# A change to a kernel

A Trainium2 kernel in Tile. Each change is traced through the code before it is run; then its result is given, and at the end why.

## The inputs

From the reference program:

~~~python
D_MODEL = 1024
BATCH = 1
SEQ = 1024
DEPTH = 2
N_MIXERS = 2
N_A_LAYERS = (DEPTH + N_MIXERS - 1) // N_MIXERS
N_B_LAYERS = DEPTH // N_MIXERS
SSM_EXPAND = 2
D_INNER = SSM_EXPAND * D_MODEL
HEAD_DIM = 64
N_HEADS = D_INNER // HEAD_DIM
N_GROUPS = 4
HEADS_PER_GROUP = N_HEADS // N_GROUPS
D_STATE = 128
SSM_CONV = 4
CONV_DIM = D_INNER + 2 * N_GROUPS * D_STATE
D_IN_PROJ = 2 * D_INNER + 2 * N_GROUPS * D_STATE + N_HEADS
CHUNK = 128
DT_MIN = 0.001
DT_MAX = 0.1
CONV_KERNEL = 31
D_FF = -(-8 * D_MODEL // (3 * 256)) * 256
EPS = 1e-5
kernel_name = "hybrid_ssd_conformer_trunk"
_drawn_inputs = setup_inputs
def setup_inputs(seed: int = 0) -> dict:
    key = jax.random.key(seed)
    ks = iter(jax.random.split(key, 40))
    def nrm(shape, scale):
        return jax.random.normal(next(ks), shape, jnp.float32) * scale
    na, nb = N_A_LAYERS, N_B_LAYERS
    x = nrm((BATCH, SEQ, D_MODEL), 1.0)
    u = jax.random.uniform(next(ks), (na, N_HEADS), jnp.float32)
    dt0 = jnp.exp(u * (math.log(DT_MAX) - math.log(DT_MIN)) + math.log(DT_MIN))
    dt0 = jnp.maximum(dt0, 1e-4)
    ssm_dt_bias = dt0 + jnp.log(-jnp.expm1(-dt0))
    ssm_a_log = jnp.log(jax.random.uniform(next(ks), (na, N_HEADS), jnp.float32, 1.0, 16.0))
    return {
        "x": x,
        "ssm_norm": 1.0 + nrm((na, D_MODEL), 0.05),
        "ssm_w_in": nrm((na, D_MODEL, D_IN_PROJ), D_MODEL ** -0.5),
        "ssm_conv_w": nrm((na, SSM_CONV, CONV_DIM), SSM_CONV ** -0.5),
        "ssm_conv_b": nrm((na, CONV_DIM), 0.02),
        "ssm_dt_bias": ssm_dt_bias,
        "ssm_a_log": ssm_a_log,
        "ssm_d": 1.0 + nrm((na, N_HEADS), 0.1),
        "ssm_gate_norm": 1.0 + nrm((na, D_INNER), 0.05),
        "ssm_w_out": nrm((na, D_INNER, D_MODEL), D_INNER ** -0.5),
        "cv_norm": 1.0 + nrm((nb, D_MODEL), 0.05),
        "cv_w_pw1": nrm((nb, D_MODEL, 2 * D_MODEL), D_MODEL ** -0.5),
        "cv_b_pw1": nrm((nb, 2 * D_MODEL), 0.02),
        "cv_dw_w": nrm((nb, CONV_KERNEL, D_MODEL), CONV_KERNEL ** -0.5),
        "cv_dw_b": nrm((nb, D_MODEL), 0.02),
        "cv_ln_g": 1.0 + nrm((nb, D_MODEL), 0.05),
        "cv_ln_b": nrm((nb, D_MODEL), 0.02),
        "cv_w_pw2": nrm((nb, D_MODEL, D_MODEL), D_MODEL ** -0.5),
        "cv_b_pw2": nrm((nb, D_MODEL), 0.02),
        "ffn_norm": 1.0 + nrm((DEPTH, D_MODEL), 0.05),
        "ffn_w_gate": nrm((DEPTH, D_MODEL, D_FF), D_MODEL ** -0.5),
        "ffn_w_up": nrm((DEPTH, D_MODEL, D_FF), D_MODEL ** -0.5),
        "ffn_w_down": nrm((DEPTH, D_FF, D_MODEL), D_FF ** -0.5),
        "final_norm": 1.0 + nrm((D_MODEL,), 0.05),
    }
def setup_inputs(seed=0):
    import zlib
    import numpy as np
    out = dict(_drawn_inputs(seed))
    spreads = {}
    factors = {'cv_norm': 2.73, 'cv_b_pw1': 6.642, 'cv_dw_b': 11.923, 'cv_ln_b': 7.398, 'cv_b_pw2': 4.492}
    for name, (base, spread) in spreads.items():
        noise = np.random.default_rng([zlib.crc32(name.encode()), seed]).standard_normal(out[name].shape)
        drawn = base * np.exp(spread * noise) if base else spread * noise
        out[name] = __import__('jax').numpy.asarray(drawn.astype(out[name].dtype))
    for name, factor in factors.items():
        out[name] = (out[name] * factor).astype(out[name].dtype)
    return out
~~~

## The kernel

This version passes the check below.

~~~python
from collections import deque
from contextlib import ExitStack
import concourse.bass as bass
import concourse.tile as tile
from concourse import mybir
from concourse.masks import make_identity
F32 = mybir.dt.float32
F32R = mybir.dt.float32r
AF = mybir.ActivationFunctionType
ALU = mybir.AluOpType
AX = mybir.AxisListType
PSUM = bass.MemoryType.PSUM
P = 128
L = 1024
D = 1024
T = 512
KD = D // P
NG = 4
NZ = T // P
DFF = 2816
NF = DFF // P
EPS = 1e-5
_PAR = [("ssm_norm", 8), ("conv_w", 96), ("conv_b", 24), ("gate", 16), ("dskip", 16),
        ("cv_norm", 8), ("b_pw1", 16), ("dw_w", 248), ("dw_b", 8), ("ln_g", 8), ("ln_b", 8),
        ("b_pw2", 8), ("ffn_norm", 16), ("final", 8), ("a_log", 32), ("dt_bias", 1)]
PAR_OFF = {}
_o = 0
for _n, _w in _PAR:
    PAR_OFF[_n] = _o
    _o += _w
PAR_N = _o
NBIG = 15
NSMALL = 6
AHEAD = 1
class Slots:
    def __init__(self, pool, prefix, n, shape):
        self.pool, self.prefix, self.shape = pool, prefix, shape
        self.free = deque(range(n))
        self.own = {}
        self.cnt = 0
    def new(self, name, dt=F32):
        i = self.free.popleft()
        self.cnt += 1
        t = self.pool.tile(self.shape, dt, tag=f"{self.prefix}{i}", name=f"{name}_{self.prefix}{self.cnt}")
        self.own[id(t)] = (i, t)
        return t
    def drop(self, *ts):
        for t in ts:
            i, _ = self.own.pop(id(t))
            self.free.append(i)
class Unit:
    def __init__(self, run, load=None):
        self.run, self.load = run, load
def weave(main, fill):
    out, n, m, j = [], len(main), len(fill), 0
    for i, f in enumerate(main):
        out.append(f)
        want = (i + 1) * m // n
        out += fill[j:want]
        j = want
    return out
class Trunk:
    def __init__(self, ctx, tc, io):
        self.tc, self.nc, self.io = tc, tc.nc, io
        self.cp = ctx.enter_context(tc.tile_pool(name="cp", bufs=1))
        self.wp = ctx.enter_context(tc.tile_pool(name="wp", bufs=1))
        self.ps = ctx.enter_context(tc.tile_pool(name="ps", bufs=4, space=PSUM))
        self.big = Slots(self.cp, "b", NBIG, [P, 4, T])
        self.small = Slots(self.cp, "s", NSMALL, [P, T])
        self.n = 0
        self.flip = 0
    def nm(self, s):
        self.n += 1
        return f"{s}_{self.n}"
    def bank(self, tag):
        return self.ps.tile([P, T], F32, tag=tag, name=self.nm(tag))
    def bank2(self):
        self.flip ^= 1
        return self.bank("mm" if self.flip else "ss")
    def consts(self):
        nc, cp = self.nc, self.cp
        self.par = cp.tile([P, PAR_N], F32, name="par")
        nc.sync.dma_start(self.par, self.io["par"])
        self.ident = cp.tile([P, P], F32, name="ident")
        make_identity(nc, self.ident)
        self.ones = cp.tile([P, P], F32, name="ones")
        nc.gpsimd.memset(self.ones, 1.0)
        self.avg = cp.tile([P, P], F32, name="avg")
        nc.gpsimd.memset(self.avg, 1.0 / D)
        self.le = cp.tile([P, P], F32, name="le")
        nc.gpsimd.affine_select(out=self.le, in_=self.ones, pattern=[[1, P]], compare_op=ALU.is_ge,
                                fill=0.0, base=0, channel_multiplier=-1)
        self.gt = cp.tile([P, P], F32, name="gt")
        nc.gpsimd.affine_select(out=self.gt, in_=self.ones, pattern=[[-1, P]], compare_op=ALU.is_gt,
                                fill=0.0, base=0, channel_multiplier=1)
        self.gtr = cp.tile([P, P], F32R, name="gtr")
        nc.vector.tensor_copy(self.gtr, self.gt)
        self.sel = cp.tile([8, 8, 64], F32R, name="sel")
        tmp = self.small.new("selo")
        selo = tmp[:8].rearrange("h (q c) -> h q c", c=64)
        nc.gpsimd.memset(selo, 1.0)
        nc.gpsimd.affine_select(out=selo, in_=selo, pattern=[[1, 8], [0, 64]], compare_op=ALU.is_equal,
                                fill=0.0, base=0, channel_multiplier=-1)
        nc.vector.tensor_copy(self.sel, selo)
        self.small.drop(tmp)
        self.cw = cp.tile([P, 120], F32, name="cw")
        o = PAR_OFF["conv_w"]
        nc.vector.tensor_scalar(self.cw, self.par[:, o:o + 120], 0.5, None, op0=ALU.mult)
        self.spare = cp.tile([P, 1], F32, name="spare")
        nc.gpsimd.memset(self.spare, 1.0)
        self.gh = cp.tile([P, 16], F32, name="gh")
        o = PAR_OFF["gate"]
        nc.vector.tensor_scalar(self.gh, self.par[:, o:o + 16], 0.5, None, op0=ALU.mult)
    def pcol(self, name, i, n=1):
        o = PAR_OFF[name] + i
        return self.par[:, o:o + n]
    def split(self, hi, lo, src):
        self.nc.scalar.activation(hi, src, AF.Copy)
        self.nc.vector.tensor_tensor(lo, src, hi.bitcast(F32), ALU.subtract)
    def weight(self, src, kk, cols=P):
        nc = self.nc
        st = self.wp.tile([P, 8, P], F32, tag="wst", bufs=2, name=self.nm("wst"))
        stv = st.rearrange("p k c -> p (k c)")[:, :kk * cols].rearrange("p (k c) -> p k c", c=cols)
        nc.sync.dma_start(stv, src)
        out = []
        for k0 in range(0, kk, 4):
            n = min(4, kk - k0)
            hi = self.wp.tile([P, 4, P], F32R, tag="whi", bufs=4, name=self.nm("whi"))
            lo = self.wp.tile([P, 4, P], F32R, tag="wlo", bufs=4, name=self.nm("wlo"))
            self.split(hi[:, :n, :cols], lo[:, :n, :cols], stv[:, k0:k0 + n])
            out += [(hi[:, k, :cols], lo[:, k, :cols]) for k in range(n)]
        return out
    def gemm(self, acc, w, rhs):
        n, tot = 0, 3 * len(w)
        for (wh, wl), (xh, xl) in zip(w, rhs):
            for a, b in ((wl, xh), (wh, xl), (wh, xh)):
                self.nc.tensor.matmul(acc, a, b, start=n == 0, stop=n == tot - 1)
                n += 1
    def sq_add(self, key, x):
        nc = self.nc
        if key not in self.sums:
            self.sums[key] = self.small.new("ssum")
            nc.scalar.activation(self.sums[key], x, AF.Square)
            return
        s = self.sums[key]
        q = self.small.new("sq")
        nc.scalar.activation(q, x, AF.Square)
        nc.vector.tensor_tensor(s, s, q, ALU.add)
        self.small.drop(q)
    def sqrt_table(self):
        self.nc.scalar.activation(self.spare, self.spare, AF.Sqrt)
    def rstd_a(self, key, n, tag="ss"):
        nc = self.nc
        s = self.sums.pop(key)
        st = self.bank(tag)
        for z in range(NZ):
            nc.tensor.matmul(st[:, z:z + 1], s[:, z * P:(z + 1) * P], self.ones[:, :1], start=True, stop=True)
        self.small.drop(s)
        w = self.cp.tile([P, 16], F32, tag="stat", bufs=3, name=self.nm("stat"))
        v, r, t = w[:, 0:4], w[:, 4:8], w[:, 8:12]
        nc.vector.tensor_scalar(v, st[:, :4], 1.0 / n, EPS, op0=ALU.mult, op1=ALU.add)
        nc.scalar.activation(r, v, AF.Sqrt)
        nc.vector.reciprocal(r, r)
        nc.vector.tensor_tensor(t, r, r, ALU.mult)
        nc.vector.tensor_tensor(t, t, v, ALU.mult)
        nc.vector.tensor_scalar(t, t, -0.5, 1.5, op0=ALU.mult, op1=ALU.add)
        nc.vector.tensor_tensor(r, r, t, ALU.mult)
        dg = self.small.new("dg")
        d3 = dg.rearrange("p (z l) -> p z l", l=P)
        nc.vector.tensor_tensor(d3, self.ident.unsqueeze(1).to_broadcast([P, NZ, P]),
                                r.unsqueeze(2).to_broadcast([P, NZ, P]), ALU.mult)
        return dg
    def rstd_b(self, dg, tag="ss"):
        bc = self.bank(tag)
        self.nc.tensor.matmul(bc, self.ones, dg, start=True, stop=True)
        self.small.drop(dg)
        return bc
    def hv(self, b):
        return [self.h[b][d // 4][:, d % 4] for d in range(KD)]
    def norm_u(self, b, gname, g0=0, keep=None):
        nc = self.nc
        st = {}
        def first():
            st["dg"] = self.rstd_a(("h", b), D)
        def second():
            bc = self.rstd_b(st["dg"])
            if keep is not None:
                nc.scalar.activation(keep, bc, AF.Copy)
            if b in self.UB:
                self.big.drop(*self.UB.pop(b))
            bigs, u = [], []
            for d in range(KD):
                if d % 4 == 0:
                    bigs += [self.big.new("uhi", F32R), self.big.new("ulo", F32R)]
                hi, lo = bigs[-2][:, d % 4], bigs[-1][:, d % 4]
                t = self.small.new("un")
                nc.vector.scalar_tensor_tensor(t, self.hv(b)[d], self.pcol(gname, g0 + d), bc,
                                               op0=ALU.mult, op1=ALU.mult)
                self.split(hi, lo, t)
                self.small.drop(t)
                u.append((hi, lo))
            self.U[b], self.UB[b] = u, bigs
        return [Unit(first), Unit(second)]
    def raw_u(self, b, gname):
        nc = self.nc
        bigs, u = [], []
        for d in range(KD):
            if d % 4 == 0:
                bigs += [self.big.new("rhi", F32R), self.big.new("rlo", F32R)]
            hi, lo = bigs[-2][:, d % 4], bigs[-1][:, d % 4]
            x, g = self.hv(b)[d], self.pcol(gname, d)
            nc.scalar.activation(hi, x, AF.Copy, scale=g)
            nc.vector.scalar_tensor_tensor(lo, x, g, hi.bitcast(F32), op0=ALU.mult, op1=ALU.subtract)
            self.sq_add(("h", b), x)
            u.append((hi, lo))
        return u, bigs
    def drop_u(self, b):
        return Unit(lambda: self.big.drop(*self.UB.pop(b)))
    def load_x(self, b):
        for q in range(2):
            t = self.cp.tile([P, 4, T], F32, name=f"h{b}{q}")
            self.h[b].append(t)
            for j in range(4):
                self.nc.sync.dma_start(t[:, j], self.io["xT"][4 * q + j, :, b * T:(b + 1) * T])
    def x_sums(self, b):
        for x in self.hv(b):
            self.sq_add(("h", b), x)
    def mixer_setup(self):
        nc = self.nc
        b = self.big
        self.c_am = b.new("am", F32R)
        self.c_em = b.new("em")
        self.c_xd = b.new("xd")
        self.c_H = b.new("H")
        self.c_bc = b.new("bct")
        self.c_ms = b.new("ms")
        self.mix_bigs = [self.c_am, self.c_em, self.c_xd, self.c_H, self.c_bc, self.c_ms]
        self.EM = [self.c_em[:, i] for i in range(3)]
        self.EB = [self.c_em[:, 3], self.c_ms[:, 3]]
        self.XDT = [self.c_xd[:, 0], self.c_xd[:, 1]]
        self.XDD = [self.c_xd[:, 2], self.c_xd[:, 3]]
        self.CBM, self.BTOK, self.HT = (self.c_ms[:, i] for i in range(3))
        self.nE = self.nA = 0
        self.carry = self.cp.tile([P, 24, 3], F32, name="carry")
        self.XS, self.SZ, self.YN = {}, {}, {}
    def dt_path(self, b, u=None, fac=None):
        st = {}
        def load():
            st["w"] = self.weight(self.io["w_dt"], 8, 32)
        def gemm():
            st["acc"] = self.bank("mm")
            self.gemm(st["acc"][:32], st["w"], u or self.U[b])
        return [Unit(gemm, load), Unit(lambda: self.dt_post(b, st["acc"], fac))]
    def dt_post(self, b, acc, fac):
        nc, cp = self.nc, self.cp
        raw = self.small.new("dtraw")
        o = PAR_OFF["dt_bias"]
        if fac is not None:
            nc.vector.tensor_tensor(raw[:32], acc[:32], fac[:32], ALU.mult)
            acc = raw
        nc.vector.tensor_scalar(raw[:32], acc[:32], self.par[:32, o:o + 1], None, op0=ALU.add)
        tp = self.bank("ss")
        for z in range(NZ):
            nc.tensor.transpose(tp[:, z * 32:(z + 1) * 32], raw[:32, z * P:(z + 1) * P], self.ident[:32, :32])
        self.small.drop(raw)
        k = cp.tile([P, 4, 128], F32, tag="dtk", name=self.nm("dtk"))
        sa, sb = self.small.new("dta"), self.small.new("dtb")
        ar = cp.tile([P, 2, 128], F32R, tag="dtr", name=self.nm("dtr"))
        dt, a, dd, et = (k[:, i] for i in range(4))
        v, m, e, t = (sa[:, 128 * i:128 * i + 128] for i in range(4))
        t2, p = (sb[:, 128 * i:128 * i + 128] for i in range(2))
        ts, tt, stt = nc.vector.tensor_scalar, nc.vector.tensor_tensor, nc.vector.scalar_tensor_tensor
        nc.vector.tensor_copy(v, tp[:, :128])
        ts(m, v, 0.0, None, op0=ALU.max)
        stt(e, m, -2.0, v, op0=ALU.mult, op1=ALU.add)
        nc.scalar.activation(e, e, AF.Exp)
        ts(t, e, 2.0, None, op0=ALU.add)
        nc.vector.reciprocal(t, t)
        tt(t, t, e, ALU.mult)
        tt(t2, t, t, ALU.mult)
        ts(p, t2, 1.0 / 15, None, op0=ALU.mult)
        for c in (13, 11, 9, 7, 5, 3):
            stt(p, p, 1.0 / c, t2, op0=ALU.add, op1=ALU.mult)
        stt(p, p, 1.0, t, op0=ALU.add, op1=ALU.mult)
        stt(dt, p, 2.0, m, op0=ALU.mult, op1=ALU.add)
        self.small.drop(sa, sb)
        ea = cp.tile([P, 32], F32, tag="ea", name=self.nm("ea"))
        nc.scalar.activation(ea, self.pcol("a_log", 0, 32), AF.Exp)
        stt(a.rearrange("p (z h) -> p z h", h=32), dt.rearrange("p (z h) -> p z h", h=32), -1.0,
            ea.unsqueeze(1).to_broadcast([P, NZ, 32]), op0=ALU.mult, op1=ALU.mult)
        nc.scalar.activation(ar[:, 0], a, AF.Copy)
        tt(ar[:, 1], a, ar[:, 0].bitcast(F32), ALU.subtract)
        q = self.bank("ss")
        nc.tensor.matmul(q[:, :128], self.gt, a, start=True, stop=True)
        nc.tensor.matmul(q[:, 128:256], self.ones, a, start=True, stop=True)
        nc.scalar.activation(dd, q[:, :128], AF.Exp)
        tt(dd, dd, dt, ALU.mult)
        nc.scalar.activation(et, q[:, 128:256], AF.Exp)
        z3 = lambda x: x.rearrange("p (z h) -> p z h", h=32)
        self.dt, self.a, self.dd, self.et = z3(dt), z3(a), z3(dd), z3(et)
        self.ah, self.al = z3(ar[:, 0].bitcast(F32)), z3(ar[:, 1].bitcast(F32))
    def conv4(self, b, c, acc, dst, fac=None):
        nc = self.nc
        raw = self.cp.tile([P, T + 3], F32, tag="raw", bufs=2, name=self.nm("raw"))
        if b == 0:
            nc.gpsimd.memset(raw[:, :3], 0.0)
        else:
            nc.gpsimd.tensor_copy(raw[:, :3], self.carry[:, c])
        if fac is None:
            nc.scalar.activation(raw[:, 3:], acc, AF.Copy)
        else:
            nc.vector.tensor_tensor(raw[:, 3:], acc, fac, ALU.mult)
        if b == 0:
            nc.gpsimd.tensor_copy(self.carry[:, c], raw[:, T:])
        v = self.small.new("v")
        w = lambda k: self.cw[:, 4 * c + k:4 * c + k + 1]
        nc.scalar.activation(v, raw[:, 3:], AF.Identity, scale=w(3), bias=self.cw[:, 96 + c:97 + c])
        for k in (2, 1, 0):
            nc.vector.scalar_tensor_tensor(v, raw[:, k:k + T], w(k), v, op0=ALU.mult, op1=ALU.add)
        nc.scalar.activation(dst, v, AF.Tanh)
        nc.vector.scalar_tensor_tensor(dst, dst, 1.0, v, op0=ALU.add, op1=ALU.mult)
        self.small.drop(v)
    def in_proj(self, i, u=None, fac=None):
        b, g = divmod(i, NG)
        par = i % 2
        W = {}
        def load(n):
            W[n] = self.weight(self.io["w_in"][10 * g + n], 8)
        def gemm(n):
            W["acc", n] = self.bank("mm")
            self.gemm(W["acc", n], W.pop(n), u if u and n < 2 else self.U[b])
        def run(n):
            if ("acc", n) not in W:
                gemm(n)
            acc = W.pop(("acc", n))
            if n < 2:
                self.conv4(b, 16 + 4 * n + g, acc, self.c_bc[:, 2 * n + par], fac)
            elif n < 6:
                if n == 2:
                    self.XS[i] = self.big.new("xs")
                self.conv4(b, 4 * g + n - 2, acc, self.XS[i][:, n - 2])
            else:
                if n == 6:
                    self.SZ[i] = self.big.new("sz")
                s = self.SZ[i][:, n - 6]
                self.nc.scalar.activation(s, acc, AF.Tanh, scale=0.5)
                self.nc.vector.scalar_tensor_tensor(s, s, 1.0, acc, op0=ALU.add, op1=ALU.mult)
        units = [Unit(lambda n=n: run(n), lambda n=n: load(n)) for n in range(10)]
        if u:
            return [Unit(lambda n=n: gemm(n), lambda n=n: load(n)) for n in range(2)], [
                Unit(lambda n=n: run(n)) for n in range(2)] + units[2:]
        return units
    def ssd(self, i):
        nc = self.nc
        b, g = divmod(i, NG)
        par = i % 2
        BT, CT = self.c_bc[:, par], self.c_bc[:, 2 + par]
        H = self.c_H[:, g]
        zs = lambda z: slice(z * P, (z + 1) * P)
        hs = slice(8 * g, 8 * g + 8)
        st = {}
        tt = nc.vector.tensor_tensor
        r4 = lambda x: x.rearrange("p (j l) -> p j l", l=P)
        r8 = lambda x: x.rearrange("p (h q) -> p h q", q=64)
        head = lambda x, z: x[:, z, hs].unsqueeze(2).to_broadcast([P, 8, 64])
        first = lambda z: b == 0 and z == 0
        last = lambda z: b == 1 and z == NZ - 1
        def prep():
            ac = self.bank("ss")
            for z in range(NZ):
                nc.tensor.matmul(ac[:8, zs(z)], self.a[:, z, hs], self.le, start=True, stop=True)
            ea = self.small.new("eacs")
            nc.scalar.activation(ea[:8], ac[:8], AF.Exp)
            er = self.cp.tile([8, 2, T], F32R, tag="er", name=self.nm("er"))
            self.split(er[:, 0], er[:, 1], ea[:8])
            self.small.drop(ea)
            st["er"] = er
            cb = self.bank("ss")
            for z in range(NZ):
                nc.tensor.matmul(cb[:, zs(z)], BT[:, zs(z)], CT[:, zs(z)], start=True, stop=True)
            tt(r4(self.CBM), r4(cb), self.le.unsqueeze(1).to_broadcast([P, NZ, P]), ALU.mult)
            bt = self.bank("ss")
            for z in range(NZ):
                nc.tensor.transpose(bt[:, zs(z)], BT[:, zs(z)], self.ident)
            nc.scalar.activation(self.BTOK, bt, AF.Copy)
        def A(z):
            for q in range(2):
                amh, aml = self.c_am[:, self.nA % 2], self.c_am[:, 2 + self.nA % 2]
                self.nA += 1
                h4 = slice(8 * g + 4 * q, 8 * g + 4 * q + 4)
                lb = self.le.unsqueeze(1).to_broadcast([P, 4, P])
                nc.gpsimd.tensor_tensor(r4(amh), lb, self.ah[:, z, h4].unsqueeze(2).to_broadcast([P, 4, P]), ALU.mult)
                tt(r4(aml), lb, self.al[:, z, h4].unsqueeze(2).to_broadcast([P, 4, P]), ALU.mult)
                st["am", z, q] = (amh, aml)
            xt = self.bank("ss")
            for j in range(4):
                nc.tensor.transpose(xt[:, zs(j)], self.XS[i][:, j, zs(z)], self.ident)
            tt(r8(self.XDT[z % 2]), r8(xt), head(self.dt, z), ALU.mult)
            if not last(z):
                tt(r8(self.XDD[z % 2]), r8(xt), head(self.dd, z), ALU.mult)
        def B(z):
            for q in range(2):
                amh, aml = st.pop(("am", z, q))
                sg = self.bank("ss")
                nc.tensor.matmul(sg, self.gtr, aml, start=True, stop=False)
                nc.tensor.matmul(sg, self.gtr, amh, start=False, stop=True)
                E = self.EM[self.nE % 3]
                self.nE += 1
                nc.scalar.activation(E, sg, AF.Exp)
                tt(r4(E), r4(E), self.CBM[:, zs(z)].unsqueeze(1).to_broadcast([P, 4, P]), ALU.mult)
                st["m", z, q] = E
            if not first(z):
                eb = self.bank("ss")
                for j in range(4):
                    lt = self.sel.rearrange("p q c -> p (q c)")[:, zs(j)]
                    nc.tensor.matmul(eb[:, zs(j)], lt, st["er"][:, 1, zs(z)], start=True, stop=False)
                    nc.tensor.matmul(eb[:, zs(j)], lt, st["er"][:, 0, zs(z)], start=False, stop=True)
                nc.scalar.activation(self.EB[z % 2], eb, AF.Copy)
        def C(z):
            XS, SZ = self.XS[i], self.SZ[i]
            EB = self.EB[z % 2]
            if not first(z):
                O = self.bank("ss")
                for j in range(4):
                    nc.tensor.matmul(O[:, zs(j)], H[:, zs(j)], CT[:, zs(z)], start=True, stop=True)
                tt(EB, EB, O, ALU.mult)
            Y = self.bank("ss")
            for q in range(2):
                E = st.pop(("m", z, q))
                for r in range(4):
                    hh = 4 * q + r
                    po = 64 * (hh % 2)
                    nc.tensor.matmul(Y[po:po + 64, zs(hh // 2)], self.XDT[z % 2][:, hh * 64:(hh + 1) * 64],
                                     E[:, zs(r)], start=True, stop=True)
            if not last(z):
                S = self.bank("ss")
                nc.tensor.matmul(S, self.BTOK[:, zs(z)], self.XDD[z % 2], start=True, stop=True)
                if first(z):
                    nc.scalar.activation(H, S, AF.Copy)
                else:
                    nc.gpsimd.tensor_tensor(r8(self.HT), r8(H), head(self.et, z), ALU.mult)
                    tt(H, self.HT, S, ALU.add)
            if not first(z):
                tt(EB, EB, Y, ALU.add)
            for j in range(4):
                src = Y[:, zs(j)] if first(z) else EB[:, zs(j)]
                nc.vector.scalar_tensor_tensor(EB[:, zs(j)], XS[:, j, zs(z)], self.pcol("dskip", 4 * g + j), src,
                                               op0=ALU.mult, op1=ALU.add)
            tt(SZ[:, :, zs(z)], SZ[:, :, zs(z)], r4(EB), ALU.mult)
            if z == 0:
                self.sums["g", i] = self.small.new("gsum")
            sq = self.small.new("gsq")
            nc.scalar.activation(r4(sq), SZ[:, :, zs(z)], AF.Square, scale=0.5)
            nc.vector.tensor_reduce(self.sums["g", i][:, zs(z)], sq.rearrange("p (j l) -> p l j", l=P),
                                    axis=AX.X, op=ALU.add)
            self.small.drop(sq)
        def t1():
            self.big.drop(self.XS.pop(i))
            st["dg"] = self.rstd_a(("g", i), 512)
        def t2():
            SZ = self.SZ.pop(i)
            bc = self.rstd_b(st["dg"])
            yh, yl = self.big.new("yh", F32R), self.big.new("yl", F32R)
            for j in range(4):
                nc.vector.scalar_tensor_tensor(SZ[:, j], SZ[:, j], self.gh[:, 4 * g + j:4 * g + j + 1], bc,
                                               op0=ALU.mult, op1=ALU.mult)
                self.split(yh[:, j], yl[:, j], SZ[:, j])
            self.big.drop(SZ)
            self.YN[i] = (yh, yl)
        steps = [prep, lambda: A(0), lambda: B(0), lambda: A(1)]
        for z in range(NZ):
            steps.append(lambda z=z: C(z))
            if z + 1 < NZ:
                steps.append(lambda z=z: B(z + 1))
            if z + 2 < NZ:
                steps.append(lambda z=z: A(z + 2))
        return [Unit(f) for f in steps + [t1, t2]]
    def add_h(self, b, d, acc, done=False):
        h = self.hv(b)[d]
        self.nc.vector.tensor_tensor(h, h, acc, ALU.add)
        if done:
            self.sq_add(("h", b), h)
    def w_out(self, i):
        b, g = divmod(i, NG)
        W = {}
        def load(d):
            W[d] = self.weight(self.io["w_out"][8 * g + d], 4)
        def run(d):
            yh, yl = self.YN[i]
            acc = self.bank("mm")
            self.gemm(acc, W.pop(d), [(yh[:, j], yl[:, j]) for j in range(4)])
            self.add_h(b, d, acc, g == NG - 1)
            if d == KD - 1:
                self.big.drop(yh, yl)
        return [Unit(lambda d=d: run(d), lambda d=d: load(d)) for d in range(KD)]
    def ffn(self, l, f0, nf, blocks, done=()):
        nc = self.nc
        hid, W = {b: [] for b in blocks}, {}
        def hl(b, f):
            t = hid[b][f // 2]
            return t[:, f % 2], t[:, 2 + f % 2]
        def load_gu(f, s):
            W[f, s] = self.weight(self.io["w_gu"][l, f0 + f, :, s], 8)
        def gu(f, s):
            w = W.pop((f, s))
            for b in blocks:
                W["acc", b, s] = self.bank2()
                self.gemm(W["acc", b, s], w, self.U[b])
            if s == 0:
                return
            for b in blocks:
                if f % 2 == 0:
                    hid[b].append(self.big.new("hid", F32R))
                t = self.small.new("sg")
                nc.scalar.activation(t, W.pop(("acc", b, 0)), AF.Silu)
                nc.vector.tensor_tensor(t, t, W.pop(("acc", b, 1)), ALU.mult)
                self.split(*hl(b, f), t)
                self.small.drop(t)
        def load_dn(d):
            W["d", d] = self.weight(self.io["w_dn"][l, d, :, f0:f0 + nf], nf)
        def dn(d):
            w = W.pop(("d", d))
            if d == 0 and done:
                self.sqrt_table()
            for b in blocks:
                acc = self.bank2()
                self.gemm(acc, w, [hl(b, f) for f in range(nf)])
                self.add_h(b, d, acc, b in done)
                if d == KD - 1:
                    self.big.drop(*hid[b])
        return ([Unit(lambda f=f, s=s: gu(f, s), lambda f=f, s=s: load_gu(f, s)) for f in range(nf) for s in range(2)],
                [Unit(lambda d=d: dn(d), lambda d=d: load_dn(d)) for d in range(KD)])
    def chain(self, *specs):
        parts = [self.ffn(*s) for s in specs]
        out = list(parts[0][0])
        for (_, dn), nxt in zip(parts, parts[1:] + [None]):
            if nxt:
                out += nxt[0][:1] + dn + nxt[0][1:]
            else:
                out += dn
        return out
    def pw1(self, b):
        nc = self.nc
        W = {}
        def load(j, s):
            W[j, s] = self.weight(self.io["w_pw1"][j, :, s], 8)
        def run(j, s):
            W["acc", s] = self.bank2()
            self.gemm(W["acc", s], W.pop((j, s)), self.U[b])
            if s == 0:
                return
            if b == 0 and j % 2 == 0:
                self.ci.append(self.big.new("ci"))
            dst = self.ci[j // 2].rearrange("p (a q) t -> p a (q t)", a=2)[:, j % 2, b * T:(b + 1) * T]
            t = self.small.new("sig")
            nc.scalar.activation(t, W.pop(("acc", 1)), AF.Sigmoid, bias=self.pcol("b_pw1", 8 + j))
            nc.vector.scalar_tensor_tensor(dst, W.pop(("acc", 0)), self.pcol("b_pw1", j), t, op0=ALU.add, op1=ALU.mult)
            self.small.drop(t)
            if j == 7:
                self.big.drop(*self.UB.pop(b))
        return [Unit(lambda j=j, s=s: run(j, s), lambda j=j, s=s: load(j, s)) for j in range(8) for s in range(2)]
    def conv31(self, b, delay):
        nc, tc = self.nc, self.tc
        def tile_(j):
            keep = tc.cur_priority
            tc.cur_priority = keep + delay
            if j % 4 == 0:
                self.co[b].append(self.big.new("co"))
            c = self.co[b][j // 4][:, j % 4]
            x = self.ci[j // 2].rearrange("p (a q) t -> p a (q t)", a=2)[:, j % 2]
            w = lambda s: self.pcol("dw_w", 31 * j + 30 - s)
            nc.vector.tensor_scalar(c, x[:, b * T:(b + 1) * T], w(0), self.pcol("dw_b", j), op0=ALU.mult, op1=ALU.add)
            for s in range(1, 31):
                if b == 0:
                    nc.vector.scalar_tensor_tensor(c[:, s:], x[:, :T - s], w(s), c[:, s:], op0=ALU.mult, op1=ALU.add)
                else:
                    nc.vector.scalar_tensor_tensor(c, x[:, T - s:2 * T - s], w(s), c, op0=ALU.mult, op1=ALU.add)
            if b == 1 and j % 2 == 1:
                self.big.drop(self.ci[j // 2])
            tc.cur_priority = keep
        return [Unit(lambda j=j: tile_(j)) for j in range(8)]
    def cnorm(self, b):
        nc = self.nc
        st = {}
        cs = lambda: [self.co[b][j // 4][:, j % 4] for j in range(8)]
        def total():
            s = st["s"] = self.small.new("msum")
            c = cs()
            nc.vector.tensor_tensor(s, c[0], c[1], ALU.add)
            for x in c[2:]:
                nc.vector.tensor_tensor(s, s, x, ALU.add)
        def center():
            mu = self.bank2()
            nc.tensor.matmul(mu, self.avg, st["s"], start=True, stop=True)
            self.small.drop(st["s"])
            for c in cs():
                nc.vector.tensor_tensor(c, c, mu, ALU.subtract)
                self.sq_add(("c", b), c)
        def first():
            st["dg"] = self.rstd_a(("c", b), D)
        def second():
            bc = self.rstd_b(st["dg"])
            bigs, u = [], []
            for j, c in enumerate(cs()):
                if j % 4 == 0:
                    bigs += [self.big.new("lh", F32R), self.big.new("ll", F32R)]
                nc.vector.tensor_tensor(c, c, bc, ALU.mult)
                nc.scalar.activation(c, c, AF.Silu, scale=self.pcol("ln_g", j), bias=self.pcol("ln_b", j))
                hi, lo = bigs[-2][:, j % 4], bigs[-1][:, j % 4]
                self.split(hi, lo, c)
                u.append((hi, lo))
            self.big.drop(*self.co[b])
            self.LU[b], self.LB[b] = u, bigs
        return [Unit(f) for f in (total, center, first, second)]
    def pw2(self, b):
        nc = self.nc
        W = {}
        def load(d):
            W[d] = self.weight(self.io["w_pw2"][d], 8)
        def run(d):
            acc = self.bank2()
            self.gemm(acc, W.pop(d), self.LU[b])
            h = self.hv(b)[d]
            nc.vector.scalar_tensor_tensor(h, acc, self.pcol("b_pw2", d), h, op0=ALU.add, op1=ALU.add)
            self.sq_add(("h", b), h)
            if d == KD - 1:
                self.big.drop(*self.LB[b])
        return [Unit(lambda d=d: run(d), lambda d=d: load(d)) for d in range(KD)]
    def final(self, b):
        nc = self.nc
        st = {}
        def first():
            st["dg"] = self.rstd_a(("h", b), D)
        def second():
            bc = self.rstd_b(st["dg"])
            for d in range(KD):
                h = self.hv(b)[d]
                nc.vector.scalar_tensor_tensor(h, h, self.pcol("final", d), bc, op0=ALU.mult, op1=ALU.mult)
                nc.sync.dma_start(self.io["yT"][d, :, b * T:(b + 1) * T], h)
        return [Unit(first), Unit(second)]
    def run(self):
        self.h = {0: [], 1: []}
        self.U, self.UB, self.sums, self.LU, self.LB = {}, {}, {}, {}, {}
        self.ci, self.co = [], {0: [], 1: []}
        call = lambda f, *a: Unit(lambda: f(*a))
        self.consts()
        self.load_x(0)
        self.mixer_setup()
        fac = self.small.new("fac")
        raw, rb = self.raw_u(0, "ssm_norm")
        dt = self.dt_path(0, raw, fac)
        early, ip = self.in_proj(0, raw, fac)
        nu = self.norm_u(0, "ssm_norm", 0, fac)
        q = dt[:1] + early[:1] + nu[:1] + early[1:] + nu[1:] + dt[1:] + ip[:2]
        q += [call(lambda: self.big.drop(*rb)), call(lambda: self.small.drop(fac))] + ip[2:]
        q += [call(self.load_x, 1)]
        for i in range(8):
            wo = self.w_out(i - 1) if i else []
            post = []
            if i == 3:
                dtp = self.dt_path(1)
                ip = self.in_proj(4)
                fill = [self.drop_u(0), call(self.x_sums, 1)] + wo[:2] + self.norm_u(1, "ssm_norm") + wo[2:]
                fill += ip[:1] + dtp[:1] + ip[1:]
                post = dtp[1:]
            elif i < 7:
                ip = self.in_proj(i + 1)
                fill = ip[:3] + wo + ip[3:]
            else:
                ag, ad = self.ffn(0, 18, 4, [0])
                fill = [self.drop_u(1)] + wo[:2] + self.norm_u(0, "ffn_norm") + wo[2:] + ag[:6]
            q += weave(self.ssd(i), fill) + post
        q += [Unit(lambda: self.big.drop(*self.mix_bigs))]
        q += ag[6:] + weave(self.w_out(7), ad)
        n1 = self.norm_u(1, "ffn_norm")
        c = self.chain((0, 8, 5, [0]), (0, 13, 5, [0]), (0, 0, 4, [0, 1]), (0, 4, 4, [0, 1], [0]))
        q += c[:1] + n1[:1] + c[1:3] + n1[1:] + c[3:]
        n0 = self.norm_u(0, "cv_norm")
        p1, cv = self.pw1(0), self.conv31(0, 4000)
        c = self.chain((0, 8, 7, [1]), (0, 15, 5, [1]), (0, 20, 2, [1], [1]))
        q += n0[:1] + c[:1] + n0[1:] + c[1:2]
        for j in range(8):
            q += p1[2 * j:2 * j + 2] + (cv[j:j + 1] if j < 4 else [])
        ln, p2 = self.cnorm(0), self.pw2(0)
        n = len(c) - 12
        q += cv[4:] + c[2:n - 4] + ln[:1] + c[n - 4:n - 2] + ln[1:2] + c[n - 2:n] + ln[2:3] + c[n:n + 2] + ln[3:] + c[n + 2:]
        n1 = self.norm_u(1, "cv_norm")
        q += n1[:1] + p2[:4] + n1[1:] + p2[4:]
        p1, cv = self.pw1(1), self.conv31(1, 4000)
        n0 = self.norm_u(0, "ffn_norm", 8)
        q += n0[:1]
        for j in range(8):
            q += p1[2 * j:2 * j + 2] + cv[j:j + 1]
            if j == 0:
                q += n0[1:]
        c = self.chain((1, 0, 7, [0]), (1, 7, 7, [0]), (1, 14, 2, [0]))
        ln, p2 = self.cnorm(1), self.pw2(1)
        n1 = self.norm_u(1, "ffn_norm", 8)
        n = len(c) - 12
        q += c[:n - 4] + ln[:1] + c[n - 4:n - 2] + ln[1:2] + c[n - 2:n] + ln[2:3] + c[n:n + 2] + ln[3:] + c[n + 2:-6]
        q += p2 + n1[:1] + c[-6:-3] + n1[1:] + c[-3:]
        f0, f1 = self.final(0), self.final(1)
        c = self.chain((1, 16, 3, [0, 1]), (1, 19, 3, [0, 1], [0]), (1, 0, 7, [1]), (1, 7, 7, [1]), (1, 14, 2, [1], [1]))
        n = 2 * (6 + 8)
        q += c[:n + 2] + f0[:1] + c[n + 2:n + 4] + f0[1:] + c[n + 4:] + f1
        self.emit(q)
    def emit(self, q):
        loads = [k for k, u in enumerate(q) if u.load]
        done = 0
        for k, u in enumerate(q):
            while done < len(loads) and (loads[done] <= k or sum(1 for x in loads[:done] if x >= k) < 1 + AHEAD):
                q[loads[done]].load()
                done += 1
            u.run()
def build(nc, tc, io):
    with ExitStack() as ctx:
        Trunk(ctx, tc, io).run()
def layout(inputs):
    import numpy as np
    f = {k: np.asarray(v) for k, v in inputs.items()}
    cols = lambda v: v.reshape(-1, P).T
    def tiles(w, k):
        return w.reshape(k, P, -1, P).transpose(2, 1, 0, 3)
    pieces = {
        "ssm_norm": cols(f["ssm_norm"][0]),
        "conv_w": f["ssm_conv_w"][0].reshape(4, 24, P).transpose(2, 1, 0).reshape(P, 96),
        "conv_b": cols(f["ssm_conv_b"][0]),
        "gate": cols(f["ssm_gate_norm"][0]),
        "dskip": cols(np.repeat(f["ssm_d"][0], 64)),
        "cv_norm": cols(f["cv_norm"][0]),
        "b_pw1": cols(f["cv_b_pw1"][0]),
        "dw_w": f["cv_dw_w"][0].reshape(31, 8, P).transpose(2, 1, 0).reshape(P, 248),
        "dw_b": cols(f["cv_dw_b"][0]),
        "ln_g": cols(f["cv_ln_g"][0]),
        "ln_b": cols(f["cv_ln_b"][0]),
        "b_pw2": cols(f["cv_b_pw2"][0]),
        "ffn_norm": f["ffn_norm"].reshape(16, P).T,
        "final": cols(f["final_norm"]),
        "a_log": np.broadcast_to(f["ssm_a_log"][0], (P, 32)),
        "dt_bias": np.tile(f["ssm_dt_bias"][0], 4).reshape(P, 1),
    }
    a = {"par": np.concatenate([pieces[n] for n, _ in _PAR], axis=1)}
    a["xT"] = f["x"][0].T.reshape(KD, P, L)
    w = f["ssm_w_in"][0]
    t = tiles(w[:, :5120], 8)
    order = []
    for g in range(NG):
        order += [32 + g, 36 + g] + [16 + 4 * g + j for j in range(4)] + [4 * g + j for j in range(4)]
    a["w_in"] = t[order]
    a["w_dt"] = w[:, 5120:].reshape(8, P, 32).transpose(1, 0, 2)
    wo = f["ssm_w_out"][0].reshape(4, 4, P, 8, P).transpose(0, 3, 2, 1, 4)
    a["w_out"] = wo.reshape(32, P, 4, P)
    gu = np.stack([f["ffn_w_gate"].reshape(2, 8, P, NF, P), f["ffn_w_up"].reshape(2, 8, P, NF, P)], axis=0)
    a["w_gu"] = gu.transpose(1, 4, 3, 0, 2, 5)
    a["w_dn"] = f["ffn_w_down"].reshape(2, NF, P, 8, P).transpose(0, 3, 2, 1, 4)
    a["w_pw1"] = f["cv_w_pw1"][0].reshape(8, P, 2, 8, P).transpose(3, 1, 2, 0, 4)
    a["w_pw2"] = tiles(f["cv_w_pw2"][0], 8)
    return {k: np.ascontiguousarray(v) for k, v in a.items()}
def kernel(**inputs):
    import concourse.bacc as _bacc
    from concourse.bass_utils import run_bass_kernel_spmd as _run
    arrays = layout(inputs)
    nc = _bacc.Bacc("TRN2", target_bir_lowering=False, num_devices=1)
    io = {}
    for name, a in arrays.items():
        io[name] = nc.dram_tensor(name, a.shape, mybir.dt.from_np(a.dtype), kind="ExternalInput").ap()
    io["yT"] = nc.dram_tensor("yT", (KD, P, L), F32, kind="ExternalOutput").ap()
    with tile.TileContext(nc) as tc:
        build(nc, tc, io)
    r = _run(nc, [arrays], core_ids=[0])
    return r.results[0]["yT"].reshape(D, L).T.reshape(1, L, D)
~~~

## The check

Each version is built for the chip and then run in the instruction-level simulator with its race detector on. The run must end, and the outputs must be finite and agree with the reference within bounds. A version can fail by a data race, a semaphore race, a deadlock, NaN or inf, wrong values, a read of memory that it has not written, or a refusal by the build. The simulator fills memory that was never written with NaN and refuses most reads of bytes that still belong to an earlier tile. Tile gives a tile its slot at its first write; tiles of one tag take their slots in the order in which the code first writes them, while other ready work may be reordered; a deadlock over slots is found when the kernel is built. The race detector takes semaphore waits and drains, with what follows from them, as order. Queue order serves between TensorE's matmuls and transposes, except in the row-tile case below; on another engine it does not order a compute instruction's write after an earlier compute instruction's read, whatever the distance. It also counts as data races, when nothing orders them, two engines on one PSUM bank and 32-partition quadrant, reads included; two matmuls from different row tiles of one tiling mode into one bank and quadrant; and two Pool instructions in which different Q7 cores both read or both write the same 16 partitions, the cores being counted from each operand's start partition. A wait on an engine's compute instruction covers its earlier compute instructions. Most reads of SBUF or PSUM bytes last written under another tensor's name are refused, padding included.

## Change 1, to the kernel above

~~~diff
--- before.py
+++ after.py
@@ -64,19 +64,27 @@
         self.tc, self.nc, self.io = tc, tc.nc, io
         self.cp = ctx.enter_context(tc.tile_pool(name="cp", bufs=1))
         self.wp = ctx.enter_context(tc.tile_pool(name="wp", bufs=1))
-        self.ps = ctx.enter_context(tc.tile_pool(name="ps", bufs=4, space=PSUM))
+        self.ps = ctx.enter_context(tc.tile_pool(name="ps", bufs=1, space=PSUM))
+        self.banks(mm=(0, 1, 2, 3), ss=(4, 5, 6, 7))
         self.big = Slots(self.cp, "b", NBIG, [P, 4, T])
         self.small = Slots(self.cp, "s", NSMALL, [P, T])
         self.n = 0
-        self.flip = 0
+        self.weng = None
     def nm(self, s):
         self.n += 1
         return f"{s}_{self.n}"
+    def banks(self, **use):
+        self.use, self.turn = use, dict.fromkeys(use, 0)
     def bank(self, tag):
-        return self.ps.tile([P, T], F32, tag=tag, name=self.nm(tag))
+        if tag not in self.use:
+            tag = "all" if "all" in self.use else "mm"
+        i = self.use[tag][self.turn[tag] % len(self.use[tag])]
+        self.turn[tag] += 1
+        r = self.ps.tile([P, T], F32, tag=f"p{i}", name=self.nm(f"p{i}"))
+        print("BANK", i, tag, self.n, getattr(self,"kk",None), self.tc.cur_priority)
+        return r
     def bank2(self):
-        self.flip ^= 1
-        return self.bank("mm" if self.flip else "ss")
+        return self.bank("all")
     def consts(self):
         nc, cp = self.nc, self.cp
         self.par = cp.tile([P, PAR_N], F32, name="par")
@@ -107,16 +115,15 @@
         o = PAR_OFF["conv_w"]
         nc.vector.tensor_scalar(self.cw, self.par[:, o:o + 120], 0.5, None, op0=ALU.mult)
         self.spare = cp.tile([P, 1], F32, name="spare")
-        nc.gpsimd.memset(self.spare, 1.0)
         self.gh = cp.tile([P, 16], F32, name="gh")
         o = PAR_OFF["gate"]
         nc.vector.tensor_scalar(self.gh, self.par[:, o:o + 16], 0.5, None, op0=ALU.mult)
     def pcol(self, name, i, n=1):
         o = PAR_OFF[name] + i
         return self.par[:, o:o + n]
-    def split(self, hi, lo, src):
+    def split(self, hi, lo, src, eng=None):
         self.nc.scalar.activation(hi, src, AF.Copy)
-        self.nc.vector.tensor_tensor(lo, src, hi.bitcast(F32), ALU.subtract)
+        (eng or self.nc.vector).tensor_tensor(lo, src, hi.bitcast(F32), ALU.subtract)
     def weight(self, src, kk, cols=P):
         nc = self.nc
         st = self.wp.tile([P, 8, P], F32, tag="wst", bufs=2, name=self.nm("wst"))
@@ -127,7 +134,7 @@
             n = min(4, kk - k0)
             hi = self.wp.tile([P, 4, P], F32R, tag="whi", bufs=4, name=self.nm("whi"))
             lo = self.wp.tile([P, 4, P], F32R, tag="wlo", bufs=4, name=self.nm("wlo"))
-            self.split(hi[:, :n, :cols], lo[:, :n, :cols], stv[:, k0:k0 + n])
+            self.split(hi[:, :n, :cols], lo[:, :n, :cols], stv[:, k0:k0 + n], self.weng)
             out += [(hi[:, k, :cols], lo[:, k, :cols]) for k in range(n)]
         return out
     def gemm(self, acc, w, rhs):
@@ -136,19 +143,24 @@
             for a, b in ((wl, xh), (wh, xl), (wh, xh)):
                 self.nc.tensor.matmul(acc, a, b, start=n == 0, stop=n == tot - 1)
                 n += 1
-    def sq_add(self, key, x):
-        nc = self.nc
+    def sq_add(self, key, x, pool=False):
+        nc = self.nc
+        def square(to):
+            if pool:
+                nc.gpsimd.tensor_tensor(to, x, x, ALU.mult)
+            else:
+                nc.scalar.activation(to, x, AF.Square)
         if key not in self.sums:
             self.sums[key] = self.small.new("ssum")
-            nc.scalar.activation(self.sums[key], x, AF.Square)
+            square(self.sums[key])
             return
         s = self.sums[key]
         q = self.small.new("sq")
-        nc.scalar.activation(q, x, AF.Square)
+        square(q)
         nc.vector.tensor_tensor(s, s, q, ALU.add)
         self.small.drop(q)
-    def sqrt_table(self):
-        self.nc.scalar.activation(self.spare, self.spare, AF.Sqrt)
+    def sqrt_table(self, s):
+        self.nc.scalar.activation(self.spare, s[:, :1], AF.Sqrt)
     def rstd_a(self, key, n, tag="ss"):
         nc = self.nc
         s = self.sums.pop(key)
@@ -211,7 +223,7 @@
             x, g = self.hv(b)[d], self.pcol(gname, d)
             nc.scalar.activation(hi, x, AF.Copy, scale=g)
             nc.vector.scalar_tensor_tensor(lo, x, g, hi.bitcast(F32), op0=ALU.mult, op1=ALU.subtract)
-            self.sq_add(("h", b), x)
+            self.sq_add(("h", b), x, d % 2 == 0)
             u.append((hi, lo))
         return u, bigs
     def drop_u(self, b):
@@ -249,7 +261,7 @@
             st["w"] = self.weight(self.io["w_dt"], 8, 32)
         def gemm():
             st["acc"] = self.bank("mm")
-            self.gemm(st["acc"][:32], st["w"], u or self.U[b])
+            self.gemm(st["acc"][:32], st["w"], self.U[b] if u is None else u)
         return [Unit(gemm, load), Unit(lambda: self.dt_post(b, st["acc"], fac))]
     def dt_post(self, b, acc, fac):
         nc, cp = self.nc, self.cp
@@ -328,7 +340,7 @@
             W[n] = self.weight(self.io["w_in"][10 * g + n], 8)
         def gemm(n):
             W["acc", n] = self.bank("mm")
-            self.gemm(W["acc", n], W.pop(n), u if u and n < 2 else self.U[b])
+            self.gemm(W["acc", n], W.pop(n), self.U[b] if u is None or n > 1 else u)
         def run(n):
             if ("acc", n) not in W:
                 gemm(n)
@@ -346,7 +358,7 @@
                 self.nc.scalar.activation(s, acc, AF.Tanh, scale=0.5)
                 self.nc.vector.scalar_tensor_tensor(s, s, 1.0, acc, op0=ALU.add, op1=ALU.mult)
         units = [Unit(lambda n=n: run(n), lambda n=n: load(n)) for n in range(10)]
-        if u:
+        if u is not None:
             return [Unit(lambda n=n: gemm(n), lambda n=n: load(n)) for n in range(2)], [
                 Unit(lambda n=n: run(n)) for n in range(2)] + units[2:]
         return units
@@ -520,8 +532,8 @@
             W["d", d] = self.weight(self.io["w_dn"][l, d, :, f0:f0 + nf], nf)
         def dn(d):
             w = W.pop(("d", d))
-            if d == 0 and done:
-                self.sqrt_table()
+            if d == 1 and done:
+                self.sqrt_table(self.sums["h", done[0]])
             for b in blocks:
                 acc = self.bank2()
                 self.gemm(acc, w, [hl(b, f) for f in range(nf)])
@@ -569,12 +581,16 @@
             c = self.co[b][j // 4][:, j % 4]
             x = self.ci[j // 2].rearrange("p (a q) t -> p a (q t)", a=2)[:, j % 2]
             w = lambda s: self.pcol("dw_w", 31 * j + 30 - s)
-            nc.vector.tensor_scalar(c, x[:, b * T:(b + 1) * T], w(0), self.pcol("dw_b", j), op0=ALU.mult, op1=ALU.add)
+            acc = self.bank("cv")
+            nc.vector.tensor_scalar(acc, x[:, b * T:(b + 1) * T], w(0), self.pcol("dw_b", j), op0=ALU.mult, op1=ALU.add)
             for s in range(1, 31):
                 if b == 0:
-                    nc.vector.scalar_tensor_tensor(c[:, s:], x[:, :T - s], w(s), c[:, s:], op0=ALU.mult, op1=ALU.add)
+                    nc.vector.scalar_tensor_tensor(acc[:, s:], x[:, :T - s], w(s), acc[:, s:], op0=ALU.mult, op1=ALU.add)
                 else:
-                    nc.vector.scalar_tensor_tensor(c, x[:, T - s:2 * T - s], w(s), c, op0=ALU.mult, op1=ALU.add)
+                    nc.vector.scalar_tensor_tensor(acc if s < 30 else c, x[:, T - s:2 * T - s], w(s), acc,
+                                                   op0=ALU.mult, op1=ALU.add)
+            if b == 0:
+                nc.scalar.activation(c, acc, AF.Copy)
             if b == 1 and j % 2 == 1:
                 self.big.drop(self.ci[j // 2])
             tc.cur_priority = keep
@@ -639,6 +655,7 @@
                 nc.sync.dma_start(self.io["yT"][d, :, b * T:(b + 1) * T], h)
         return [Unit(first), Unit(second)]
     def run(self):
+        nc = self.nc
         self.h = {0: [], 1: []}
         self.U, self.UB, self.sums, self.LU, self.LB = {}, {}, {}, {}, {}
         self.ci, self.co = [], {0: [], 1: []}
@@ -647,11 +664,16 @@
         self.load_x(0)
         self.mixer_setup()
         fac = self.small.new("fac")
-        raw, rb = self.raw_u(0, "ssm_norm")
+        raw = []
         dt = self.dt_path(0, raw, fac)
         early, ip = self.in_proj(0, raw, fac)
+        dt[0].load()
+        early[0].load()
+        u, rb = self.raw_u(0, "ssm_norm")
+        raw += u
         nu = self.norm_u(0, "ssm_norm", 0, fac)
-        q = dt[:1] + early[:1] + nu[:1] + early[1:] + nu[1:] + dt[1:] + ip[:2]
+        dt[0].load = early[0].load = None
+        q = dt[:1] + nu + early + dt[1:] + ip[:2]
         q += [call(lambda: self.big.drop(*rb)), call(lambda: self.small.drop(fac))] + ip[2:]
         q += [call(self.load_x, 1)]
         for i in range(8):
@@ -670,15 +692,15 @@
                 ag, ad = self.ffn(0, 18, 4, [0])
                 fill = [self.drop_u(1)] + wo[:2] + self.norm_u(0, "ffn_norm") + wo[2:] + ag[:6]
             q += weave(self.ssd(i), fill) + post
-        q += [Unit(lambda: self.big.drop(*self.mix_bigs))]
+        q += [Unit(lambda: self.big.drop(*self.mix_bigs)), call(self.phase, 8)]
         q += ag[6:] + weave(self.w_out(7), ad)
         n1 = self.norm_u(1, "ffn_norm")
         c = self.chain((0, 8, 5, [0]), (0, 13, 5, [0]), (0, 0, 4, [0, 1]), (0, 4, 4, [0, 1], [0]))
         q += c[:1] + n1[:1] + c[1:3] + n1[1:] + c[3:]
         n0 = self.norm_u(0, "cv_norm")
-        p1, cv = self.pw1(0), self.conv31(0, 4000)
+        p1, cv = self.pw1(0), self.conv31(0, 1000)
         c = self.chain((0, 8, 7, [1]), (0, 15, 5, [1]), (0, 20, 2, [1], [1]))
-        q += n0[:1] + c[:1] + n0[1:] + c[1:2]
+        q += n0[:1] + c[:1] + n0[1:] + c[1:2] + [call(self.phase, 6, nc.gpsimd)]
         for j in range(8):
             q += p1[2 * j:2 * j + 2] + (cv[j:j + 1] if j < 4 else [])
         ln, p2 = self.cnorm(0), self.pw2(0)
@@ -686,7 +708,7 @@
         q += cv[4:] + c[2:n - 4] + ln[:1] + c[n - 4:n - 2] + ln[1:2] + c[n - 2:n] + ln[2:3] + c[n:n + 2] + ln[3:] + c[n + 2:]
         n1 = self.norm_u(1, "cv_norm")
         q += n1[:1] + p2[:4] + n1[1:] + p2[4:]
-        p1, cv = self.pw1(1), self.conv31(1, 4000)
+        p1, cv = self.pw1(1), self.conv31(1, 1200)
         n0 = self.norm_u(0, "ffn_norm", 8)
         q += n0[:1]
         for j in range(8):
@@ -698,12 +720,16 @@
         n1 = self.norm_u(1, "ffn_norm", 8)
         n = len(c) - 12
         q += c[:n - 4] + ln[:1] + c[n - 4:n - 2] + ln[1:2] + c[n - 2:n] + ln[2:3] + c[n:n + 2] + ln[3:] + c[n + 2:-6]
+        q += [call(self.phase, 8)]
         q += p2 + n1[:1] + c[-6:-3] + n1[1:] + c[-3:]
         f0, f1 = self.final(0), self.final(1)
         c = self.chain((1, 16, 3, [0, 1]), (1, 19, 3, [0, 1], [0]), (1, 0, 7, [1]), (1, 7, 7, [1]), (1, 14, 2, [1], [1]))
         n = 2 * (6 + 8)
         q += c[:n + 2] + f0[:1] + c[n + 2:n + 4] + f0[1:] + c[n + 4:] + f1
         self.emit(q)
+    def phase(self, n, weng=None):
+        self.banks(all=tuple(range(n)), cv=tuple(range(n, 8)))
+        self.weng = weng
     def emit(self, q):
         loads = [k for k, u in enumerate(q) if u.load]
         done = 0
@@ -711,6 +737,7 @@
             while done < len(loads) and (loads[done] <= k or sum(1 for x in loads[:done] if x >= k) < 1 + AHEAD):
                 q[loads[done]].load()
                 done += 1
+            self.kk=k
             u.run()
 def build(nc, tc, io):
     with ExitStack() as ctx:
~~~

### Trace

1. The diff, in order.
- Pool `ps` goes from `bufs=4` under tags mm and ss to `bufs=1` under tags p0..p7. `banks`/`bank` choose a bank by fixed rotation, with a debug print; `bank2` draws from "all".
- The memset of `spare` is removed, and `sqrt_table` now writes `spare` from a column of the sums.
- `split` and `weight` take an engine for the low part.
- `sq_add` may square on Pool; `raw_u` uses that for even d.
- `u or self.U[b]` becomes a None test.
- `dn` calls `sqrt_table` at d == 1.
- `conv31` accumulates in a PSUM bank "cv"; its delays are 1000 and 1200.
- `run` loads two weights early and fills list `raw` late; `phase(8)`, `phase(6, nc.gpsimd)`, `phase(8)` are inserted; `emit` records `kk`.

2. PSUM space. Eight tags p0..p7, each [128, 512] fp32 with one buffer, take 2 KiB each. That is 8 banks, the whole 16 KiB per partition. It fits.

3. `spare`. Who writes it before a read? `nc.scalar.activation(self.spare, s[:, :1], AF.Sqrt)` only writes it, and nothing reads it. `self.sums["h", done[0]]` exists at d == 1, because `add_h` at d == 0 with `b in done` created it. This closes.

4. Late filling of `raw`. `raw += u` extends the same list object that the closures hold, and both gemms run in `emit`, afterwards. An empty list would have failed the old truth test; `u is None` does not mind. Setting `dt[0].load = early[0].load = None` keeps `emit` from loading twice. This closes.

5. Pool operands. `nc.gpsimd.tensor_tensor(to, x, x, ALU.mult)` has h and a small slot, both SBUF. The weight split under `weng` has `stv`, `hi` and `lo`, all SBUF. The Trainium skill's PSUM page forbids Pool only PSUM operands, and none is here. Input and output start at partition 0, so each core stays on its own 16 partitions.

6. `conv31` in PSUM. The accumulator is fp32, and each `scalar_tensor_tensor` has x in SBUF and `acc` as its single PSUM tensor input. The PSUM page allows at most one PSUM tensor input on VectorE and 4-byte writes. For b = 0 ScalarE copies the bank to `c`; for b = 1 step s = 30 writes `c`. All of `c` is written. Legal.

7. Mixer phase, mm over p0..p3. Which accumulators stay open across units? At i = 3, dt_path(1) takes bank k, then in_proj(4) units n = 1, 2, 3 take the next three, and n = 4 wants k again. `dt_post` stands later in the code. Can its first read go ahead? It writes `raw` in a small slot. With gsum held, five slots a..e are free before n = 4: n = 4 takes a, the square of C(3) takes b, n = 5 takes c, dg takes d, so `raw` takes e. The last owner of e is the v of n = 3, which does not wait on bank k. The read of dt's accumulator can therefore be scheduled before n = 4. No cycle there.

8. Phase 8, the chain with done [0] followed by (1, 0, 7, [1]). The open gate accumulator sits in bank k; dn takes two banks per d, so d = 3, b = 1 wants k. The silu that releases k needs a small slot t. The sums take a, the squares of d = 1..7 take b, c, d, e, f, b, c, and t gets d, last owned by the square of d = 3, b = 0. That square depends on bank k+7, not on k. It closes, narrowly.

9. Phase 6, rotation over p0..p5. The chain is (0, 8, 7, [1]), (0, 15, 5, [1]), (0, 20, 2, [1], [1]). Indices: 0-13 gate/up units; 14 next gate; 15-22 dn; 23-31 rest; 32 the third spec's gu(0, 0); 33-40 dn; 41-43 rest; 44-51 dn. The length is 52, so `n = len(c) - 12` is 40. The queue holds `c[2:36]`, total, `c[36:38]`, center, `c[38:40]`, first, `c[40:42]`, second.

10. Banks in that stretch, calling the bank of unit 32 k. Every draw is "all", since "ss" and "mm" fall through to it. Units 33, 34, 35 take k+1, k+2, k+3; total takes none; units 36 and 37 take k+4 and k+5; then `mu = self.bank2()` in center takes k+6, which modulo 6 is k. Do conv banks disturb the count? No: "cv" has its own turn over (6, 7). So `mu` needs the slot that unit 32's accumulator holds.

11. What releases that accumulator? Its only reader is `nc.scalar.activation(t, W.pop(("acc", b, 0)), AF.Silu)` in unit 41, gu(0, 1), with `t = self.small.new("sg")`. Could the scheduler move that silu ahead of center? It would need t's small slot.

12. Small slots, six free a..f (the h sums of both blocks have been popped by their norms, and the next ones start later).
- total: msum = a.
- center: after the `mu` matmul msum drops, leaving b, c, d, e, f, a. `sq_add` takes sums = b, then seven squares take c, d, e, f, a, c, d. The queue is e, f, a, c, d.
- first: sums b drops; dg takes e. The queue is f, a, c, d, b.
- unit 41: t takes f.
The previous owner of f is the square of the fifth tile of c in center. That square reads `c` after `nc.vector.tensor_tensor(c, c, mu, ALU.subtract)`, so it needs `mu`.

13. The cycle. `mu` waits for bank k; bank k waits for the silu; the silu waits for slot f; slot f waits for a square that comes after `mu`. Would another starting order of the deque help? Every slot queued at unit 41 was used in center by a square or sum computed after `mu`, so whichever is popped, the dependence stands. Tiles of one tag are first written in code order, so t cannot overtake that square, and `mu` cannot overtake unit 32's tile.

14. Did the earlier form have this? Tags mm and ss each had four buffers, so `mu` could use any free buffer of its tag and the open accumulator merely occupied one. The fixed one-buffer tags remove that freedom.

15. Weighing. No data race, unwritten read or illegal operand was found in steps 2 to 6, and the mixer and done chains close. The cycle of step 13 depends on no timing: it comes from bank rotation and slot order, both fixed as the code is traced. The forecast is a slot deadlock between `mu` and the silu of unit 41, met when the schedule is built.

Verdict before the run: it deadlocks (chance of passing: 4 in 100).

### Result

The version deadlocked.

~~~text
DeadlockException: Deadlock detected!
Tile p4_1920_13027 (needed by I-13028, InstMatmult from kernel.py::610) is waiting for a slot of tag 'p4' of pool 'ps' (bufs=1); all of that tag's slots are held by p4_1884_12849.
Tile whi_1966_13349 (needed by I-13351, InstActivation from kernel.py::125) is waiting for a slot of tag 'whi' of pool 'wp' (bufs=4); all of that tag's slots are held by whi_1950_13262, whi_1954_13298, whi_1958_13314, whi_1962_13332.
Tile wst_1973_13381 (needed by I-13382, InstDMACopy from kernel.py::131) is waiting for a slot of tag 'wst' of pool 'wp' (bufs=2); all of that tag's slots are held by wst_1965_13347, wst_1969_13364.
If the tiles on a line above must be live at the same time, raise bufs= for their tag or give some of them another tag.
  line 795, in kernel: with tile.TileContext(nc) as tc:
~~~

## Trying a fix

Steps 10 to 13 found this cycle. The names fit: `p4_1920_13027` is `mu`, `p4_1884_12849` the open gate accumulator, and the 36 names between them are those steps' draws and loads. The whi and wst lines are followers. `cnorm(1)` repeats the pattern, so `center` needs a bank outside "all".

~~~diff
--- before.py
+++ after.py
@@ -607,5 +607,5 @@
                 nc.vector.tensor_tensor(s, s, x, ALU.add)
         def center():
-            mu = self.bank2()
+            mu = self.bank("cv")
             nc.tensor.matmul(mu, self.avg, st["s"], start=True, stop=True)
             self.small.drop(st["s"])
~~~

Both `center` units run in phase 6, so `mu` gets p6, then p7. Their last owners are conv tiles that `mu` needs finished anyway. The next dn then wants bank k, but the silu freeing k needs only a slot released after `mu`, which no longer waits on k. The later `rstd` draws find closed banks. No bank is added. The risk is a hidden fault in the later schedule, or a race or wrong value that the build stop concealed. Chance of passing: 86 in 100.

The patched version passed the check.

The run confirms that the patched version builds and passes; it was not run on a chip. The patch cures the cycle and keeps six banks in "all". In its place the second conv tile of block 1 gets p6 only after `mu` has been used, instead of right after a conv tile of block 0. "the 36 names between them" is off by one: 35 lie between, and `mu` is the 36th. That `center` "needs a bank outside" is too strong: reading the gate's accumulator earlier would serve. Step 8's chain still closes narrowly.

## Why change 1 failed

The deciding rule is the stated check's: tiles of one tag are first written in code order, and a tile gets its slot at that first write. With one buffer per tag, which is the code's choice, a draw from p0..p5 cannot pass an accumulator still open on its bank. Before the change four buffers under mm and four under ss let `mu` take another buffer while the gate's accumulator stayed open.

On a chip. The build stops while the instructions are being ordered, so no program exists and nothing reaches a chip.

The trace in hindsight. Steps 10 to 13 decided it, and they hold: the bank pair is in the message, while the small-slot edge is not printed and rests on the recount of the code. Step 8's chain was not named in the message, and the patched version passes with that chain and its open gate as they were.

To carry over. When tags with several buffers become one-buffer tags in fixed rotation, count the draws between an accumulator's first write and its last reader, and check whether that reader needs another slot freed only by work behind the colliding draw.
